# A change to a kernel

A Trainium2 kernel in raw Bass. Each change is traced through the code before it is run; then its result is given, and at the end why.

## The inputs

From the reference program:

~~~python
D_MODEL = 1024
BATCH = 1
SEQ = 512
DEPTH = 2
D_ATTN = 512
ATTN_HEADS = 4
ATTN_QK_DIM = 64
ATTN_V_DIM = 128
Q_BLOCK = 128
REL_BUCKETS = 32
REL_MAX_DISTANCE = 128
SUBLN_EPS = 1e-5
D_HYENA = 512
HYENA_ORDER = 2
HYENA_SHORT_CONV = 3
N_DIRS = 2
FILTER_BANDS = 16
FILTER_EMB = 2 * FILTER_BANDS + 1
FILTER_WIDTH = 64
FAST_DECAY_PCT = 0.3
SLOW_DECAY_PCT = 1.5
DECAY_TARGET = 1e-2
NORM_EPS = 1e-6
FILTER_CH = N_DIRS * HYENA_ORDER * D_HYENA
W_IN_COLS = 4 * D_ATTN + 4 * D_HYENA + 2 * D_MODEL
GDN_HEADS = 4
GDN_DK = 128
GDN_DV = 128
GDN_CHUNK = 64
CONV_K = 4
MLA_HEADS = 8
MLA_Q_LORA = 384
MLA_KV_LORA = 256
MLA_NOPE = 128
MLA_ROPE = 64
MLA_DV = 128
ROPE_THETA = 10000.0
LRU_WIDTH = 512
LRU_BLOCKS = 8
LRU_BW = LRU_WIDTH // LRU_BLOCKS
RG_C = 8.0
RMS_EPS = 1e-6
L2_EPS = 1e-6
GDN_WIDTH = GDN_HEADS * GDN_DV
MLA_WIDTH = MLA_HEADS * MLA_DV
MIX_WIDTH = GDN_WIDTH + MLA_WIDTH + LRU_WIDTH
MLA_QK = MLA_NOPE + MLA_ROPE
IN_WIDTH = sum(IN_SPLITS)
def setup_inputs(seed=0):
    out = dict(first_inputs(seed))
    for name, value in second_inputs(seed + 1).items():
        if name != "x":
            out[name + "_2"] = value
    return out
def setup_inputs(seed=0):
    import zlib
    import numpy as np
    out = dict(_drawn_inputs(seed))
    spreads = {}
    factors = {'conv_b': 6.359,
     'flt_b1': 3.507,
     'flt_b2': 2.712,
     'flt_freq': 8.0,
     'norm_gain_2': 8.0,
     'gdn_out_norm_2': 8.0,
     'mla_q_norm_2': 8.0,
     'mla_kv_norm_2': 8.0,
     'lru_conv_b_2': 4.9,
     'lru_b_r_2': 27.911,
     'lru_b_i_2': 8.0,
     'final_norm_2': 26.775}
    for name, (base, spread) in spreads.items():
        noise = np.random.default_rng([zlib.crc32(name.encode()), seed]).standard_normal(out[name].shape)
        drawn = base * np.exp(spread * noise) if base else spread * noise
        out[name] = __import__('jax').numpy.asarray(drawn.astype(out[name].dtype))
    for name, factor in factors.items():
        out[name] = (out[name] * factor).astype(out[name].dtype)
    return out
~~~

## The kernel

This version passes the check below. Parts that the changes do not touch are left out, as marked.

~~~python
import math
from contextlib import ExitStack
import numpy as np
import concourse.bass as bass
from concourse import mybir
ALU = mybir.AluOpType
ACT = mybir.ActivationFunctionType
AX = mybir.AxisListType
F32 = mybir.dt.float32
F32R = mybir.dt.float32r
P = 128
S = 512
D = 1024
KT = D // P
NT = S // P
DEPTH = 2
# ... lines 17 to 30 left out
MH = 8
# ... lines 32 to 44 left out
SPLIT = ("u", "q", "k", "v", "za", "zh", "gh", "ga", "lx", "gc", "gba", "lz", "mq", "mkv", "gz", "mz",
         "wo", "wo2")
PARTS = {"A0": 0, "M0": 1, "A1": 2, "M1": 3, "B0": 4, "V0": 5, "B1": 6, "V1": 7}
def columns(parts):
    at, n = {}, 0
    for name, k in parts:
        at[name] = n
        n += k
    return at, n
# ... lines 54 to 62 left out
    (0, "ut"): [("q", 0)], (0, "us"): [("q", j) for j in range(1, 4)] + [("k", j) for j in range(4)] + [("v", 0)],
    (0, "iy"): [("v", 1)], (1, "ut"): [("v", 2)],
    (1, "us"): [("v", 3)] + [("za", j) for j in range(4)] + [("zh", 0), ("zh", 1)],
}
BESIDE_ATTENTION = [[("gh", n)] if n < KT else [("ph", n - KT)] for n in range(H * NT)]
BESIDE_LATENT = [[] for _ in range(MH * NT)]
for _h in range(1, MH):
    BESIDE_LATENT[NT * _h] = [("mz", _h - 1)]
# ... lines 71 to 76 stand in the diff
        return [(kind, l, o, n) for n in range(8)]
    for l in range(DEPTH):
        jobs += [("ss", f"A{l}")] if l else []
        for j in range(12):
            jobs += [("mlp", l, j // 2)] if j in (0, 2, 4) else []
            jobs += [("u", l, j)]
            turn, tbs = FILTERS_AFTER.get(j, (0, ()))
            jobs += [("flt", l, turn, tb, d) for tb in tbs for d in range(DIRS)]
# ... lines 85 to 92 left out
        todo = [(h, i) for h in range(H) for i in range(NT)]
        for n, (h, i) in enumerate(todo):
            if n == 0:
                jobs += [("s", l, h, i, 0), ("s", l, h, i, 1)]
            if n + 1 < len(todo):
                jobs += [("s", l, *todo[n + 1], 0), ("s", l, *todo[n + 1], 1)]
            jobs += [(g, l, j) for g, j in BESIDE_ATTENTION[n]]
            jobs += [("wt", l, h, i)] + ([("o", l, h - 1)] if i == 0 and h else [])
        jobs += [("ga", l, 0), ("o", l, H - 1)]
# ... lines 102 to 110 stand in the diff
        jobs += [("lb", l, j) for j in range(8)] + [("gN", l)]
        jobs += [("gB", l, h, r) for h in range(H) for r in (1, 0)] + [("mkv", l, j) for j in range(3)]
        jobs += [(g, l, tt) for tt in range(NT) for g in ("kk", "qk")] + [(g, l, tt) for g in ("kN", "vN")
                                                                          for tt in range(NT)]
        jobs += [("qs", l), ("ks", l)] + [("X0", l, tt) for tt in range(NT)]
        for n in range(1, len(LEVELS)):
            jobs += ([("qr", l, n - 3)] if n >= 3 else []) + [("P", l, n, tt) for tt in range(NT)]
            jobs += [(g, l, n, tt) for tt in range(NT) for g in (("dXT", "dX") if n < len(LEVELS) - 1 else ("dXT",))]
        jobs += [("qr", l, 3)] + [(g, l, tt) for tt in range(NT) for g in ("w", "u_")]
        for ck in range(NC_):
            jobs += [("vn", l, ck), ("qn", l, ck)] + ([("su", l, ck)] if ck < NC_ - 1 else []) + [("oc", l, ck)]
        jobs += [("kn", l, h) for h in range(MH)] + [("on", l)]
        jobs += [("vv", l, h) for h in range(MH)] + [("nb", l, h) for h in range(H)]
        todo = [(h, i) for h in range(MH) for i in range(NT)]
        for n, (h, i) in enumerate(todo):
            jobs += ([("ms", l, h, i), ("ms", l, *todo[1])] if n == 0 else [])
            jobs += ([("ms", l, *todo[n + 2])] if n + 2 < len(todo) else [])
# ... lines 128 to 135 stand in the diff
    for job in psum_plan():
        g, l, n = job[0], job[1], job[-1]
        if g in SPLIT:
            split.append(job)
        if g == "wo2":
            direct.append((job, job))
        elif g in per and n % per[g] == 0:
            direct.append((job, (g, l, n + per[g] - 1)))
    return split, direct
def load_order():
    at = {job: n for n, job in enumerate(psum_plan())}
    split, direct = weight_chunks()
    todo = [(-9, "layer", 0), (-7, "transforms", 0), (-6, "bias rows", 0)]
    todo += [(at[split[n - 4]] + 0.1 if n >= 4 else -10 if n < 2 else -8, "split", n) for n in range(len(split))]
    for n in range(len(direct)):
        todo.append((-5 if n < 2 else at[direct[n - 2][1]] + 0.2, "direct", n))
    for l in range(DEPTH):
        todo += [(at["flt", l, 0, 3, 1] + 0.3, "filter weights", l), (at["u", l, 9] + 0.3, "park", l),
                 (at["iy", l, 0, 3] + 0.3, "unpark", l),
                 (at["iy", l, 1, 3] + 0.3, "bias", l), (at["os", l, H - 1] + 0.3, "x in", f"A{l}"),
                 (at["ps", l] + 0.3, "x out", f"A{l}"), (at["mo", l, MH - 1] + 0.4, "x in", f"B{l}")]
        if l:
            todo += [(at["os", l - 1, H - 1] + 0.4, "layer", l), (at["wo2", l - 1, KT - 1] + 0.3, "x out", f"B{l - 1}")]
    todo += [(at["ps", DEPTH - 1] + 0.2, "gate blocks", 0), (at["mo", 0, MH - 1] + 0.3, "gate blocks", 1)]
    return [what for _, *what in sorted(todo)]
NORMS = {"A0": 0, "A1": 1, "B0": 2, "B1": 3, "F": 4}
LV = len(LEVELS)
STEPS = {
    "ones": (), "relb": (H,), "sq": (5, KT), "h": (5, KT), "h_hi": (8, KT), "h_lo": (8, KT // 2), "h_lo_odd": (8, KT // 2),
    "post": (DEPTH, KT), "x": (DEPTH, KT // 2), "x_odd": (DEPTH, KT // 2),
    "lam_sums": (DEPTH, 2), "lam_exp": (DEPTH,), "uc_mid": (DEPTH, 12),
    "lmax": (DEPTH, H, NT, 2), "exp": (DEPTH, H, NT, 2), "w": (DEPTH, H, NT), "o_sq": (DEPTH, H), "ya": (DEPTH, H),
    "mlp_arg": (DEPTH, 3), "mlp_sb": (DEPTH, 3), "decay": (DEPTH, ORDERS, 4), "pq1": (DEPTH, ORDERS, 4),
    "hg": (DEPTH, ORDERS), "yeo": (DEPTH, ORDERS, 4), "z_out": (DEPTH, ORDERS, 4), "zh_used": (DEPTH, 4),
    "ga_sig": (DEPTH, 2), "gh_sig": (DEPTH, 2), "gated": (DEPTH, KT), "post_sq": (DEPTH, KT),
# ... lines 171 to 177 left out
    "mmax": (DEPTH, MH, NT), "mp": (DEPTH, MH, NT), "mixed": (DEPTH, 12),
}
def program(nc, t):
    ctx = ExitStack()
    with ctx:
# ... lines 183 to 195 left out
        ones = sb("ones", [P, P])
# ... lines 197 to 209 left out
        def region(plan):
            at, n = {}, 0
            for name, size in plan:
                at[name] = n
                n += size
            assert n <= ARENA, n
            return at
        def view(at, name, *shape):
            n = int(np.prod(shape))
            a = arena[:, at[name]:at[name] + n]
# ... lines 220 to 223 left out
        HYENA = 16640
# ... lines 225 to 250 left out
        def tiles8(at):
            return arena[:, at:at + KT * S].rearrange("p (k s) -> p k s", k=KT)
        rb = region([("oa", 2048), ("oc", 2048), ("mq", 1536), ("mkv", 1024), ("kr", 512), ("v", 2048), ("lt", 2048),
                     ("kbe", 2048), ("XT", 2048), ("X", 2048), ("q", 2048), ("k", 2048), ("qg", 2048), ("at", 2048),
# ... lines 255 to 261 left out
        dtm, ltm = view(rb, "at", 4, H, P), view(rb, "lt", 4, H, P)
# ... lines 263 to 274 left out
        qn, kn = view({"qn": rb["lt"]}, "qn", MH, S), view({"kn": rb["XT"]}, "kn", MH, S)
        vn, PT = view({"vn": rb["q"]}, "vn", MH, S), view({"PT": rb["qg"]}, "PT", 2, 4, S)
        ob, pm = view({"ob": rb["Pm"]}, "ob", MH, S), view(rb, "spare", 3, S)
        zm, zg = qn, kn
        xs = {"A0": tiles8(HYENA), "A1": tiles8(HYENA), "B0": tiles8(HYENA), "B1": tiles8(rb["q"]), "F": tiles8(rb["q"])}
        hs = {"A0": tiles8(HYENA + KT * S), "B1": tiles8(rb["q"] + KT * S)}
        hs.update({"A1": hs["A0"], "B0": hs["A0"], "F": hs["B1"]})
        lu, lr, li, la, lbb = (view(rb, n, 4, S) for n in ("lt", "XT", "X", "qg", "at"))
# ... lines 283 to 299 left out
        PLACE = {job: (n % 8, n // 8 + 1) for n, job in enumerate(psum_plan())}
# ... lines 301 to 312 left out
        SPLIT_AT = {job: n for n, job in enumerate(split)}
        DIRECT_AT = {first: n for n, (first, last) in enumerate(direct)}
# ... lines 315 to 326 left out
        def after(name, *index):
            return steps[name], count(name, *index)
        def bank(*job):
            return banks[PLACE[job][0]]
        def filled(*job):
            return bank_full[PLACE[job][0]]
# ... lines 333 to 340 left out
        def _(sp):
            for half in range(2):
                k = slice(4 * half, 4 * half + 4)
                sp.dma_start(xs["A0"][:, k, :], t["xT"].rearrange("(k p) s -> p k s", p=P)[:, k, :]).then_inc(x_first[half], 16)
            for dst, src in ((con[:, :], t["con"]),
                             (colA[:, :, :], t["colA"]), (colB[:, :, :], t["colB"]), (sel[:, :], t["sel"]), (heads4[:, :, :], t["heads4"])):
                sp.dma_start(dst, src).then_inc(const_in, 16)
            for kind, n in load_order():
# ... lines 349 to 357 left out
                elif kind == "layer":
# ... lines 359 to 362 left out
                    for dst, src in ((mlpw[0:EMB, 0, :], t["w1"][n]), (mlpw[:, 1, :], t["w2"][n]),
                                     (mlpw[:, 2, :], t["w3"][n]), (mlpc[:, :], t["mlpc"][n]),
                                     (lamv[:, :, :], t["lamv"][n].partition_broadcast(P))):
                        sp.dma_start(dst, src).then_inc(layer_in, 16)
# ... lines 367 to 391 left out
                elif kind == "gate blocks":
                    sp.wait_ge(*(full("mo", n - 1, MH - 1) if n else full("ps", DEPTH - 1)))
                    sp.dma_start(lw[:, :, :, :], t["lru_w"][n]).then_inc(lru_in, 16)
                elif kind == "x in":
                    l = int(n[1])
                    if n[0] == "A":
                        sp.wait_ge(*after("ya", l, H - 1))
                    else:
                        sp.wait_ge(*full("mo", l, MH - 1))
                    if n == "A0":
                        sp.dma_start(xs["A1"], t["xT"].rearrange("(k p) s -> p k s", p=P)).then_inc(x_in, 16)
                    else:
                        sp.wait_ge(x_out, 16 * NORMS[n])
                        sp.dma_start(xs["B1"] if n[0] == "B" else xs[n], t["x_park"]).then_inc(x_in, 16)
                elif kind == "x out":
                    l = int(n[1])
                    if n[0] == "A":
                        sp.wait_ge(*after("x", l, KT // 2 - 1))
                        sp.wait_ge(*after("x_odd", l, KT // 2 - 1))
                    else:
                        sp.wait_ge(*read("wo2", l, KT - 1))
                    sp.dma_start(t["x_park"], xs["A1"] if n[0] == "A" else xs["B1"]).then_inc(x_out, 16)
            for k in range(0, KT, 2):
                sp.wait_ge(*after("h", "F", k + 1))
                sp.dma_start(t["out"].rearrange("(k p) s -> p k s", p=P)[:, k:k + 2, :],
                             hs["F"][:, k:k + 2, :]).then_inc(out_done, 16)
            sp.wait_ge(out_done, 16 * KT // 2)
        @block.tensor
        def _(pe):
            mm = nc.tensor.matmul
            order = iter(psum_plan())
            def take(*job):
                assert next(order) == job, job
                n, turn = PLACE[job]
                if turn > 1:
                    pe.wait_ge(bank_read[n], turn - 1)
                return banks[n]
            def direct_w(first, kt):
                n = DIRECT_AT[first]
                pe.wait_ge(direct_in[n % 2], 16 * (n // 2 + 1))
                return wdir[:, n % 2, :].rearrange("p (j k n) -> p j k n", k=kt, n=P) if kt in (2, 4, 8) \
                    else wdir[:, n % 2, 0:2 * kt * P].rearrange("p (j k n) -> p j k n", k=kt, n=P)
            def split_tile(*job, parts=None, ps=None):
                n = SPLIT_AT[job]
                wd = width(job)
                hi, lo = (part[:, n % 2, 0:KT * wd].rearrange("p (k n) -> p k n", k=KT) for part in (w_hi, w_lo))
                begun = ps is not None
                if not begun:
                    ps = take(*job)
                pe.wait_ge(hi_done, n + 1)
                for k in range(KT):
                    if parts:
                        pe.wait_ge(*after("h_hi", PARTS[parts], k))
                    mm(ps[0:wd, 0:S], hi[:, k, :].bitcast(F32R), h_hi[:, k, :].bitcast(F32R), start=k == 0 and not begun,
                       stop=False)
                if parts:
                    pe.wait_ge(lo_done, n + 1)
                    for k in range(KT):
                        mm(ps[0:wd, 0:S], lo[:, k, :].bitcast(F32R), h_hi[:, k, :].bitcast(F32R), start=False, stop=False)
                for k in range(KT):
                    if parts:
                        pe.wait_ge(*after("h_lo_odd" if k % 2 else "h_lo", PARTS[parts], k // 2))
                    ins = mm(ps[0:wd, 0:S], hi[:, k, :].bitcast(F32R), h_lo[:, k, :].bitcast(F32R), start=False,
                             stop=bool(parts) and k == KT - 1)
                if not parts:
                    pe.wait_ge(lo_done, n + 1)
                    for k in range(KT):
                        ins = mm(ps[0:wd, 0:S], lo[:, k, :].bitcast(F32R), h_hi[:, k, :].bitcast(F32R), start=False,
                                 stop=k == KT - 1)
                ins.then_inc(filled(*job), 1)
            def column_sums(job, tiles):
                ps = take(*job)
                for n, (src, wait) in enumerate(tiles):
# ... lines 465 to 470 stand in the diff
            pe.wait_ge(bias_in, 32)
            for h in range(H):
                for half in range(2):
                    job = ("bias", h, half)
                    ps = take(*job)
                    pe.wait_ge(*after("relb", h))
                    mm(ps[:, :], relw[:, h, :], onehot[:, half * 512:half * 512 + 512], start=True, stop=True).then_inc(filled(*job), 1)
            for l in range(DEPTH):
                ph = f"A{l}"
                if l:
                    column_sums(("ss", ph), [(hs[ph][:, k, :], ("sq", ph, k)) for k in range(KT)])
                def network(n):
                    ps = take("mlp", l, n)
                    if n == 0:
                        pe.wait_ge(layer_in, 16 * 5 * (l + 1))
                        pe.wait_ge(ztab_in, 16 * (l + 1))
                        mm(ps[0:FW, 0:S], mlpw[0:EMB, 0, :], ztab, start=True, stop=True).then_inc(filled("mlp", l, n), 1)
                    else:
                        pe.wait_ge(*after("mlp_sb", l, n - 1))
                        mm(ps[0:FW, 0:S], mlpw[:, n, :], aT[0:FW, :], start=True, stop=True).then_inc(filled("mlp", l, n), 1)
                def filters(o, tb):
                    for d in range(DIRS):
                        ps = take("flt", l, o, tb, d)
                        mm(ps[:, 0:512], aT[0:FW, tb:S:RES],
                           fwo[:, d, :], start=True, stop=True).then_inc(filled("flt", l, o, tb, d), 1)
                def tile(g, j):
                    if g in SPLIT:
                        split_tile(g, l, j)
                        return
                    per, kt, src = {"pa": (2, 4, za), "ph": (2, 4, uc)}[g]
                    ps = take(g, l, j)
                    w = direct_w((g, l, j - j % per), kt)
                    for k in range(kt):
                        ins = mm(ps[:, 0:S], w[:, j % per, k, :], src[:, k, :], start=k == 0, stop=k == kt - 1)
                    ins.then_inc(filled(g, l, j), 1)
                def filter_spectrum(o):
# ... lines 507 to 509 left out
                    for n, sums in enumerate(FS_SUMS):
                        ps = take("fs", l, o, n)
                        for k, (m, pm_, r) in enumerate(sums):
                            ins = mm(ps[:, 0:512], dft[:, m, :], pq[:, pm_, r, :], start=k == 0, stop=k == len(sums) - 1)
                        ins.then_inc(filled("fs", l, o, n), 1)
                def signal_spectrum(o):
                    for n, (part, r) in enumerate(US_SUMS):
                        ps = take("us", l, o, n)
                        mm(ps[:, 0:512], dft[:, 4 * part + r, :], uN[:, r, :], start=True,
                           stop=True).then_inc(filled("us", l, o, n), 1)
                network(0)
                for j in range(12):
                    if j in (2, 4):
                        network(j // 2)
                    split_tile("u", l, j, parts=None if j else ph)
# ... lines 525 to 533 left out
                for o in range(ORDERS):
# ... lines 535 to 539 left out
                    for tb in range(4):
                        ps = take("ut", l, o, tb)
                        for ct in range(4):
                            ins = nc.tensor.transpose(ps[:, ct * P:(ct + 1) * P], uc[:, ct, tb:S:RES], ident)
                        ins.then_inc(filled("ut", l, o, tb), 1)
# ... lines 545 to 552 left out
                    out = [take("iy", l, o, ct) for ct in range(4)]
                    for r in (0, 2, 1, 3):
                        pe.wait_ge(*after("yeo", l, o, (0, 2, 1, 3).index(r)))
                        for ct in range(4):
                            for part in range(2):
                                ins = mm(out[ct][:, r * P:(r + 1) * P], YEO[:, r, part, ct * P:(ct + 1) * P],
                                         idft[:, r, part, :], start=part == 0, stop=part == 1)
                            if r == RES - 1:
                                ins.then_inc(filled("iy", l, o, ct), 1)
# ... lines 562 to 564 left out
                for h in range(H):
                    ps = take("vt", l, h)
# ... lines 567 to 569 left out
                    ins.then_inc(filled("vt", l, h), 1)
                for j in range(2, 4):
                    tile("zh", j)
                def scores(h, i):
                    for cc in range(2):
                        ps = take("s", l, h, i, cc)
                        mm(ps[:, 0:S], qA[64 * cc:64 * cc + 64, h, i * P:(i + 1) * P],
                                    kA[64 * cc:64 * cc + 64, h, :], start=True, stop=True).then_inc(filled("s", l, h, i, cc), 1)
                def turn_w(h, i):
                    ps = take("wt", l, h, i)
# ... lines 580 to 582 left out
                    ins.then_inc(filled("wt", l, h, i), 1)
                def values(h):
                    ps = take("o", l, h)
                    pe.wait_ge(*read("wt", l, h, NT - 1))
                    for kb in range(NT):
                        ins = mm(ps[:, 0:S], vA[:, h, kb * P:(kb + 1) * P], WT[:, h % 2, kb, :],
                                 start=kb == 0, stop=kb == NT - 1)
                    ins.then_inc(filled("o", l, h), 1)
# ... lines 591 to 593 left out
                for n, (h, i) in enumerate(todo):
# ... lines 595 to 603 left out
                tile("ga", 0)
                values(H - 1)
                for h in range(H):
                    for j in BEFORE_HEAD_NORM[h]:
                        tile("ga", j)
                    column_sums(("os", l, h), [(tmp[:, h % 2, :], ("o_sq", l, h))])
                for j in BEFORE_HEAD_NORM[H]:
                    tile("ga", j)
# ... lines 612 to 623 stand in the diff
                        return
                    per, kt, src = {"qn": (2, 3, cq), "qr": (2, 3, cq), "kn": (4, 2, ckv)}[g]
                    ps = take(g, l, j)
                    w = direct_w((g, l, j - j % per), kt)
                    for k in range(kt):
                        ins = mm(ps[:, 0:S], w[:, j % per, k, :], src[:, k, :], start=k == 0, stop=k == kt - 1)
                    ins.then_inc(filled(g, l, j), 1)
                def row_sums(job, srcs, waits):
                    ps = take(*job)
                    for n, src in enumerate(srcs):
                        pe.wait_ge(*after(*waits[n]))
                        ins = mm(ps[0:H, 0:S], onecol[:, H - 1 - n:2 * H - 1 - n], src, start=n == 0, stop=n == H - 1)
                    ins.then_inc(filled(*job), 1)
                for j in range(4):
                    split_tile("lx", l, j, parts=None if j else ph)
                for j in range(4):
                    tile("gc", j)
                pe.wait_ge(lru_in, 16 * (l + 1))
                for j in range(4):
                    for gate in range(2):
                        ps = take("lg", l, j, gate)
                        pe.wait_ge(*read("lx", l, j))
                        for b in range(2):
                            ins = mm(ps[64 * b:64 * b + 64, 0:S], lw[64 * b:64 * b + 64, gate, j, 0:64],
                                     lu[64 * b:64 * b + 64, j, :], start=True, stop=True)
                        ins.then_inc(filled("lg", l, j, gate), 1)
                for j in range(4, 8):
                    tile("gc", j)
                tile("gba")
                for j in range(8, 12):
                    tile("gc", j)
# ... lines 655 to 661 left out
                for j in range(8):
                    ps = take("lb", l, j)
                    if j % 4 == 0:
                        pe.wait_ge(*after("l2_inv", l, j // 4))
                    mm(ps[:, 0:S], sel[:, (j % 4) * P:(j % 4 + 1) * P], (row_q, row_k)[j // 4],
                       start=True, stop=True).then_inc(filled("lb", l, j), 1)
                ps = take("gN", l)
# ... lines 669 to 674 left out
                ins.then_inc(filled("gN", l), 1)
                for h in range(H):
                    for r in (1, 0):
                        ps = take("gB", l, h, r)
                        mm(ps[:, 0:S], sel[:, h * P:(h + 1) * P], gates[:, r, :], start=True, stop=True).then_inc(filled("gB", l, h, r), 1)
# ... lines 680 to 683 left out
                for tt in range(NT):
                    for kind, other in (("kk", kB), ("qk", qB)):
                        ps = take(kind, l, tt)
                        for h in range(H):
                            ins = mm(ps[:, h * P:(h + 1) * P], kB[:, h, tt * P:(tt + 1) * P],
                                     other[:, h, tt * P:(tt + 1) * P], start=True, stop=True)
                        ins.then_inc(filled(kind, l, tt), 1)
                for kind, src in (("kN", kB), ("vN", vB)):
                    for tt in range(NT):
                        ps = take(kind, l, tt)
                        for h in range(H):
                            ins = nc.tensor.transpose(ps[:, h * P:(h + 1) * P], src[:, h, tt * P:(tt + 1) * P], ident)
                        ins.then_inc(filled(kind, l, tt), 1)
                column_sums(("qs", l), [(cqs[:, j, :], ("cq_sq", l, j)) for j in range(3)])
                column_sums(("ks", l), [(cqs[:, j, :], ("cq_sq", l, 3 + j)) for j in range(2)])
                for tt in range(NT):
                    ps = take("X0", l, tt)
# ... lines 701 to 703 left out
                    ins.then_inc(filled("X0", l, tt), 1)
                for n in range(1, len(LEVELS)):
# ... lines 706 to 709 left out
                    for tt in range(NT):
                        ps = take("P", l, n, tt)
                        pe.wait_ge(*(after("Mt", l, tt) if n == 1 else after("Mt_next", l, n - 2, tt)))
                        pe.wait_ge(*(read("dX", l, n - 1, tt) if n > 1 else read("X0", l, tt)))
                        for h in range(H):
                            ins = mm(ps[:, h * P:(h + 1) * P], Mt[:, tt, h, :], X[:, tt, h, :], start=True, stop=True)
                        ins.then_inc(filled("P", l, n, tt), 1)
                    for tt in range(NT):
                        pe.wait_ge(*read("P", l, n, tt))
                        pe.wait_ge(*(read("dXT", l, n - 1, tt) if n > 1 else after("XT0", l, tt)))
                        ps = take("dXT", l, n, tt)
                        for h in range(H):
                            ins = mm(ps[:, h * P:(h + 1) * P], Pm[:, tt, h, :], XT[:, tt, h, :], start=True, stop=True)
                        ins.then_inc(filled("dXT", l, n, tt), 1)
                        if n < len(LEVELS) - 1:
                            ps = take("dX", l, n, tt)
                            for h in range(H):
                                ins = mm(ps[:, h * P:(h + 1) * P], XT[:, tt, h, :], Pm[:, tt, h, :],
                                         start=True, stop=True)
                            ins.then_inc(filled("dX", l, n, tt), 1)
# ... lines 730 to 732 left out
                for tt in range(NT):
                    pe.wait_ge(*read("dXT", l, len(LEVELS) - 1, tt))
                    ps = take("w", l, tt)
                    for h in range(H):
                        ins = mm(ps[:, h * P:(h + 1) * P], kbe[:, tt, h, :], XT[:, tt, h, :], start=True, stop=True)
                    ins.then_inc(filled("w", l, tt), 1)
                    ps = take("u_", l, tt)
                    for h in range(H):
                        ins = mm(ps[:, h * P:(h + 1) * P], XT[:, tt, h, :], vb[:, tt, h, :], start=True, stop=True)
                    ins.then_inc(filled("u_", l, tt), 1)
# ... lines 743 to 745 left out
                for ck in range(NC_):
# ... lines 747 to 749 left out
                    ps = take("vn", l, ck)
                    for h in range(H):
                        ins = mm(ps[part, h * P:(h + 1) * P], wT[:, tt, h, part], st[:, ck % 2, h, :],
                                 start=True, stop=True)
                    ins.then_inc(filled("vn", l, ck), 1)
                    tile("qn", ck)
                    pe.wait_ge(*read("vn", l, ck))
                    if ck < NC_ - 1:
                        ps = take("su", l, ck)
                        for h in range(H):
                            ins = mm(ps[:, h * P:(h + 1) * P], kg[part, tt, h, :], vnew[part, tt % 2, h, :],
                                     start=True, stop=True)
                        ins.then_inc(filled("su", l, ck), 1)
                    ps = take("oc", l, ck)
                    for h in range(H):
                        mm(ps[:, h * CH:(h + 1) * CH], st[:, ck % 2, h, :], qg[:, h, ck * CH:(ck + 1) * CH],
                           start=True, stop=False)
                        ins = mm(ps[:, h * CH:(h + 1) * CH], vnew[part, tt % 2, h, :], dtm[part, tt, h, part],
                                 start=False, stop=True)
                    ins.then_inc(filled("oc", l, ck), 1)
                pe.wait_ge(*after("ckv_norm", l, 1))
                for h in range(MH):
                    tile("kn", h)
                row_sums(("on", l), [onsq[:, h, :] for h in range(H)], [("on_sq", l, h) for h in range(H)])
                for h in range(MH):
                    ps = take("vv", l, h)
                    w = direct_w(("vv", l, h - h % 4), 2)
                    for tt in range(NT):
                        for k in range(2):
                            ins = mm(ps[:, tt * P:(tt + 1) * P], ckv[:, k, tt * P:(tt + 1) * P], w[:, h % 4, k, :],
                                     start=k == 0, stop=k == 1)
                    ins.then_inc(filled("vv", l, h), 1)
                for h in range(H):
                    ps = take("nb", l, h)
                    if h == 0:
                        pe.wait_ge(*after("on_inv", l))
                    mm(ps[:, 0:S], sel[:, h * P:(h + 1) * P], row_q, start=True, stop=True).then_inc(filled("nb", l, h), 1)
                def mscores(h, i):
                    n = (i + 1) * P
                    off = ROPE * (h % 2)
                    ps = take("ms", l, h, i)
                    mm(ps[:, 0:n], qn[:, h, i * P:(i + 1) * P], kn[:, h, 0:n], start=True, stop=False)
                    mm(ps[:, 0:n], qr[off:off + ROPE, h // 2, i * P:(i + 1) * P], kr[off:off + ROPE, 0:n],
                                start=False, stop=True).then_inc(filled("ms", l, h, i), 1)
                def mturn(h, i):
                    ps = take("mt", l, h, i)
# ... lines 796 to 798 left out
                    ins.then_inc(filled("mt", l, h, i), 1)
                def mvalues(h):
                    ps = take("mo", l, h)
                    pe.wait_ge(*read("mt", l, h, NT - 1))
                    for kb in range(NT):
                        ins = mm(ps[:, kb * P:S], vn[:, h, kb * P:(kb + 1) * P], PT[:, h % 2, kb, kb * P:S],
                                 start=kb == 0, stop=kb == NT - 1)
                    ins.then_inc(filled("mo", l, h), 1)
                todo = [(h, i) for h in range(MH) for i in range(NT)]
                pe.wait_ge(*read("vv", l, MH - 1))
                mscores(*todo[0])
                mscores(*todo[1])
                for n, (h, i) in enumerate(todo):
                    if n + 2 < len(todo):
                        mscores(*todo[n + 2])
                    for g, j in BESIDE_LATENT[n]:
                        tile(g, j)
                    mturn(h, i)
                    if i == 0 and h:
                        mvalues(h - 1)
                mvalues(MH - 1)
# ... lines 820 to 834 stand in the diff
            steps_done = [0]
            def link(ins):
                steps_done[0] += 1
                ins.then_inc(act_step, 1)
                act.wait_ge(act_step, steps_done[0])
            act.dma_start(onehot, t["onehot"]).then_inc(bias_in, 16)
            act.dma_start(relb[:, :], t["rel_bias"]).then_inc(bias_in, 16)
            def split_weights(n):
# ... lines 843 to 849 left out
            def parts_hi(ph, src, wait):
                for k in range(KT):
                    act.wait_ge(*wait(k))
                    a(h_hi[:, k, :].bitcast(F32R), src[:, k, :], ACT.Copy).then_inc(up("h_hi", PARTS[ph], k), 1)
            def squares(ph, x_done):
                for k in range(KT):
                    if ph in ("B1", "F"):
                        await_split("wo2", NORMS[ph] - 3, k)
                    act.wait_ge(*x_done(k))
                    a(hs[ph][:, k, :], xs[ph][:, k, :], ACT.Square).then_inc(up("sq", ph, k), 1)
                    act.wait_ge(*after("sq", ph, k))
# ... lines 861 to 864 left out
            act.wait_ge(*after("ones"))
            squares("A0", lambda k: (x_first[k // 4], 16))
            root(("ss", "A0"), D, EPS6)
# ... lines 868 to 873 left out
            for l in range(DEPTH):
                ph = f"A{l}"
                ca = lambda name, n=0: colA[:, l, COL_A[name] + n:COL_A[name] + n + 1]
                if l:
                    squares(ph, lambda k: after("x_odd" if k % 2 else "x", l - 1, k // 2))
                    root(("ss", ph), D, EPS6)
                parts_hi(ph, hs[ph], lambda k: after("h", ph, k))
# ... lines 881 to 929 left out
                def signal_twos(o):
                    act.wait_ge(*after("hg", l, 1))
                    for n, (part, r) in enumerate(US_SUMS):
# ... lines 933 to 995 left out
                for n, (h, i) in enumerate(todo):
# ... lines 997 to 1010 left out
                for h in range(H):
                    for sq in ((0, 1), (2,), (3,), ())[h]:
                        if sq >= 2:
                            act.wait_ge(*full("os", l, sq - 2))
                        a(tmp[:, sq % 2, :], oA[:, sq, :], ACT.Square).then_inc(up("o_sq", l, sq), 1)
                        act.wait_ge(*after("o_sq", l, sq))
# ... lines 1017 to 1026 left out
                parts_hi(f"M{l}", PA, lambda k: after("gated", l, k))
                for j in range(KT):
                    await_split("wo", l, j)
                    a(PH[:, j, :], bank("wo", l, j)[:, 0:S], ACT.Copy).then_inc(release("wo", l, j), 1)
                    act.wait_ge(*read("wo", l, j))
                    a(hs["A0"][:, j, :], PH[:, j, :], ACT.Square).then_inc(up("post_sq", l, j), 1)
                root(("ps", l), D, EPS6)
            for l in range(DEPTH):
                ph = f"B{l}"
                cb = lambda name, n=0: colB[:, l, COL_B[name] + n:COL_B[name] + n + 1]
                squares(ph, lambda k: read("wo2", l - 1, k) if l else
                        after("x_odd" if k % 2 else "x", DEPTH - 1, k // 2))
                root(("ss", ph), D, EPS6)
                parts_hi(ph, hs[ph], lambda k: after("h", ph, k))
# ... lines 1041 to 1047 left out
                def conv_mid(j):
                    await_split("gc", l, j)
                    a(gqkv(j), bank("gc", l, j)[:, 0:S], ACT.Identity, scale=cb("gw", 36 + j),
# ... lines 1051 to 1064 left out
                for j in range(4):
                    await_split("lx", l, j)
                    a(lu[:, j, :], bank("lx", l, j)[:, 0:S], ACT.Identity, scale=cb("lw", 12 + j),
# ... lines 1068 to 1073 left out
                for j in range(4):
                    for gate, dst, bcol in ((0, lr, "br"), (1, li, "bi")):
                        act.wait_ge(*full("lg", l, j, gate))
                        a(dst[:, j, :], bank("lg", l, j, gate)[:, 0:S], ACT.Sigmoid, bias=cb(bcol, j)).then_inc(release("lg", l, j, gate), 1)
# ... lines 1078 to 1102 left out
                for j in range(12):
                    act.wait_ge(*read("gc", l, j))
# ... lines 1105 to 1136 left out
                for j in range(5):
                    if j == 3:
                        act.wait_ge(*full("qs", l))
                    src = cq[:, j, :] if j < 3 else ckv[:, j - 3, :]
                    a(cqs[:, j % 3, :], src, ACT.Square).then_inc(up("cq_sq", l, j), 1)
# ... lines 1142 to 1177 left out
                for h in range(MH):
                    keep(("kn", l, h), kn[:, h, :])
                row_root(("on", l), row_q, P)
                for h in range(MH):
                    keep(("vv", l, h), vn[:, h, :])
                act.wait_ge(*after("qr_sb", l, 3))
                todo = [(h, i) for h in range(MH) for i in range(NT)]
# ... lines 1185 to 1192 left out
                def mkeep(h, i):
                    act.wait_ge(*full("mt", l, h, i))
                    if i == 0 and h >= 2:
                        act.wait_ge(*full("mo", l, h - 2))
# ... lines 1197 to 1199 left out
                def keep_values(h):
                    act.wait_ge(*full("mo", l, h))
                    a(ob[:, h, :], bank("mo", l, h)[:, 0:S], ACT.Copy).then_inc(release("mo", l, h), 1)
                mexps(*todo[0])
                mexps(*todo[1])
                for n, (h, i) in enumerate(todo):
                    if n + 2 < len(todo):
                        mexps(*todo[n + 2])
                    for g, j in BESIDE_LATENT[n]:
                        keep((g, l, j), (zm if g == "mz" else zg)[:, j, :])
# ... lines 1210 to 1215 left out
                keep_values(MH - 1)
                keep(("mz", l, MH - 1), zm[:, MH - 1, :])
                a(zm[:, 4:8, :], zm[:, 4:8, :], ACT.Silu).then_inc(up("z_silu", l, 2), 1)
                parts_hi(f"V{l}", ob, lambda k: after("mixed", l, 4 + k))
            squares("F", lambda k: read("wo2", DEPTH - 1, k))
            root(("ss", "F"), D, EPS6)
        @block.vector
        def _(dve):
# ... lines 1224 to 1229 left out
            link(v.memset(ones[:, :], 1.0))
            link(v.memset(onecol[:, :], 0.0))
            link(v.memset(onecol[:, H - 1:H], 1.0))
            for n, val in enumerate((1e-6, 1e-5, 0.0, 1.0, 1.0)):
                link(v.memset(small[:, n:n + 1], val))
            v.memset(relw[:, :, :], 0.0).then_inc(up("ones",), 1)
            dve.wait_ge(*after("ones",))
# ... lines 1237 to 1243 left out
            def lo_odd(ph, src):
                for k in range(1, KT, 2):
                    dve.wait_ge(*after("h_hi", PARTS[ph], k))
                    v.tensor_tensor(h_lo[:, k, :].bitcast(F32R), src[:, k, :], h_hi[:, k, :],
                                    ALU.subtract).then_inc(up("h_lo_odd", PARTS[ph], k // 2), 1)
            def norm_in(ph, gain):
                dve.wait_ge(*read("ss", ph))
                recip()
                for k in range(KT):
                    v.scalar_tensor_tensor(hs[ph][:, k, :], xs[ph][:, k, :], gain(k), rs[:, :], ALU.mult, ALU.mult).then_inc(up("h", ph, k), 1)
                if ph != "F":
                    lo_odd(ph, hs[ph])
            for l in range(DEPTH):
                ph = f"A{l}"
# ... lines 1258 to 1414 left out
                for n, (h, i) in enumerate(todo):
# ... lines 1416 to 1422 left out
                        v.tensor_tensor(PH[:, j, :], bank("ph", l, j)[:, 0:S], PH[:, j, :], ALU.mult).then_inc(release("ph", l, j), 1)
# ... lines 1424 to 1431 left out
                for j in range(KT):
                    dve.wait_ge(*full("pa", l, j))
                    dve.wait_ge(*after("ga_sig", l, j // 4))
                    v.tensor_tensor(PA[:, j, :], bank("pa", l, j)[:, 0:S], PA[:, j, :], ALU.mult).then_inc(release("pa", l, j), 1)
                    dve.wait_ge(*read("pa", l, j))
                    dve.wait_ge(*read("ph", l, j))
                    v.tensor_tensor(PA[:, j, :], PA[:, j, :], PH[:, j, :], ALU.add).then_inc(up("gated", l, j), 1)
                lo_odd(f"M{l}", PA)
# ... lines 1440 to 1442 left out
                for k in range(KT):
                    v.scalar_tensor_tensor(PH[:, k, :], PH[:, k, :], ca("post", k), rs[:, :], ALU.mult,
                                           ALU.mult).then_inc(up("post", l, k), 1)
                    if k % 2:
                        dve.wait_ge(*after("post", l, k - 1))
                        v.tensor_tensor(xs["A0"][:, k - 1, :], xs["A0"][:, k - 1, :], PH[:, k - 1, :],
# ... lines 1449 to 1459 left out
            for l in range(DEPTH):
                ph = f"B{l}"
                cb = lambda name, n=0: colB[:, l, COL_B[name] + n:COL_B[name] + n + 1]
                norm_in(ph, lambda k: cb("norm", k))
                for j in range(4):
                    dve.wait_ge(*after("lx_mid", l, j))
                    ps = bank("lx", l, j)
                    for tap in (2, 1, 0):
# ... lines 1468 to 1470 left out
                        if tap == 0:
                            ins.then_inc(release("lx", l, j), 1)
                            dve.wait_ge(*read("lx", l, j))
                        else:
                            link(ins)
                def conv(j):
                    dve.wait_ge(*after("gc_mid", l, j))
                    ps = bank("gc", l, j)
                    for tap in (2, 1, 0):
# ... lines 1480 to 1482 left out
                        if tap == 0:
                            ins.then_inc(release("gc", l, j), 1)
                            dve.wait_ge(*read("gc", l, j))
# ... lines 1486 to 1533 left out
                for n, row in enumerate((row_q, row_k)):
# ... lines 1535 to 1663 left out
                todo = [(h, i) for h in range(MH) for i in range(NT)]
# ... lines 1665 to 1682 left out
                for n, (h, i) in enumerate(todo):
# ... lines 1684 to 1686 left out
                for j in range(8):
# ... lines 1688 to 1691 left out
                    else:
                        dve.wait_ge(*read("mo", l, j - 4))
                        v.tensor_tensor(ob[:, j - 4, :], ob[:, j - 4, :], zm[:, j - 4, :], ALU.mult).then_inc(up("mixed", l, j), 1)
                dve.wait_ge(*after("z_silu", l, 2))
                for j in range(4, MH):
                    dve.wait_ge(*read("mo", l, j))
                    v.tensor_tensor(ob[:, j, :], ob[:, j, :], zm[:, j, :], ALU.mult).then_inc(up("mixed", l, 4 + j), 1)
                lo_odd(f"V{l}", ob)
                dve.wait_ge(x_in, 16 * (DEPTH + l + 1))
                for k in range(KT):
                    dve.wait_ge(*full("wo2", l, k))
                    v.tensor_tensor(xs["F"][:, k, :], xs["F"][:, k, :], bank("wo2", l, k)[:, 0:S], ALU.add).then_inc(release("wo2", l, k), 1)
                    dve.wait_ge(*read("wo2", l, k))
            norm_in("F", lambda k: colB[:, 0, COL_B["fin"] + k:COL_B["fin"] + k + 1])
        @block.gpsimd
        def _(pool):
            starts = {}
            for l in range(DEPTH):
                for ph, src, job in ((f"A{l}", hs[f"A{l}"], ("u", l, 0)), (f"M{l}", PA, ("wo", l, 0)),
                                     (f"B{l}", hs[f"B{l}"], ("lx", l, 0)), (f"V{l}", ob, ("wo2", l, 0))):
                    starts[SPLIT_AT[job] + 2] = ph, src
# ... lines 1713 to 1718 left out
            def add_odd(l):
                for k in range(1, KT, 2):
                    pool.wait_ge(*after("post", l, k))
                    nc.gpsimd.tensor_tensor(xs["A0"][:, k, :], xs["A0"][:, k, :], PH[:, k, :],
                                            ALU.add).then_inc(up("x_odd", l, k // 2), 1)
            for n in range(len(split)):
                for l in range(DEPTH):
                    if n == SPLIT_AT["mz", l, 0] + 2:
                        next_blocks(l)
                    if n in starts and starts[n][0] == ("A1", "B0")[l]:
                        add_odd(l)
                if n in starts:
                    ph, src = starts[n]
                    for k in range(0, KT, 2):
                        pool.wait_ge(*after("h_hi", PARTS[ph], k))
                        nc.gpsimd.tensor_tensor(h_lo[:, k, :].bitcast(F32R), src[:, k, :], h_hi[:, k, :],
# ... lines 1735 to 1758 left out
def transforms():
# ... lines 1760 to 1762 left out
    for r in range(RES):
        n = RES * np.arange(P) + r
        th = np.pi * ((2 * k[None, :] + 1) * n[:, None] % (4 * S)) / (2 * S)
        for part, m in enumerate((np.cos(th), -np.sin(th))):
# ... lines 1767 to 1770 left out
def constants(t):
# ... lines 1772 to 1775 left out
    for n, s in enumerate(LEVELS):
# ... lines 1777 to 1786 left out
def kernel(**inputs):
# ... lines 1788 to 1793 left out
    def table(*parts):
        return np.stack([np.concatenate([cols(f(l)) for f in parts], 1) for l in range(DEPTH)], 1)
    w2 = x["w_in_2"]
    widths = (512, 512, 512, 4, 4, 512, QL, KVL, ROPE, 1024, 512, 512)
    cut = dict(zip(("gq", "gk", "gv", "gb", "ga", "gz", "mq", "mkv", "mkr", "mz", "lx", "lz"),
# ... lines 1799 to 1802 left out
    cut["gc"] = np.concatenate([cut["gq"], cut["gk"], cut["gv"]], -1)
    first = dict(zip(("q", "k", "v", "za", "u", "zh", "ga", "gh"),
                     np.split(x["w_in"], np.cumsum((512, 512, 512, 512, 1536, 512, 1024))[:].tolist(), axis=-1)))
    uq = x["mla_w_uq_2"].reshape(DEPTH, QL, MH, P + ROPE)
    ukv = x["mla_w_ukv_2"].reshape(DEPTH, KVL, MH, 2 * P)
    whole = {**cut, **{g: first[g] for g in ("q", "k", "v", "za", "u", "zh", "gh")}}
    whole["ga_"] = first["ga"]
    whole.update(pa=x["w_pa"], ph=x["w_ph"], wo=x["w_out"], qn=uq[..., :P].reshape(DEPTH, QL, -1),
                 qr=uq[..., P:].reshape(DEPTH, QL, -1), kn=ukv[..., :P].reshape(DEPTH, KVL, -1),
                 vv=ukv[..., P:].reshape(DEPTH, KVL, -1))
    whole["wo2"] = np.concatenate([x["w_out_2"][:, 1536:], x["w_out_2"][:, :1536]], 1)
    def chunk(g, l, n, tiles=1, rows=slice(None)):
        w = whole["ga_" if g == "ga" else g][l][rows, n * P:(n + tiles) * P]
        w = w.reshape(w.shape[0] // P, P, tiles, -1).transpose(1, 2, 0, 3).reshape(P, -1)
        return np.pad(w, ((0, 0), (0, CHUNK - w.shape[1])))
    split, direct = weight_chunks()
    w_split = np.stack([chunk(job[0], job[1], job[2] if len(job) > 2 else 0,
                              rows=slice(D, 2 * D) if job[0] == "wo2" else slice(None)) for job in split])
    w_direct = np.stack([chunk(a[0], a[1], a[2], b[2] - a[2] + 1,
                               rows=slice(0, D) if a[0] == "wo2" else slice(None)) for a, b in direct])
    lru = np.zeros((DEPTH, P, 2, 4, ROPE), np.float32)
    for g, n in enumerate(("lru_w_r_2", "lru_w_i_2")):
# ... lines 1825 to 1861 left out
~~~

## The check

Each version is built for the chip and then run in the instruction-level simulator with its race detector on. The run must end, and the outputs must be finite and agree with the reference within bounds. A version can fail by a data race, a semaphore race, a deadlock, NaN or inf, wrong values, a read of memory that it has not written, or a refusal by the build. The simulator fills memory that was never written with NaN and refuses most reads of bytes that still belong to an earlier tile.

## Change 1, to the kernel above

~~~diff
--- before.py
+++ after.py
@@ -71,6 +71,9 @@
 for _h, _n in enumerate((10, 18, 22, 26)):
     BESIDE_LATENT[_n] = [("gz", _h)]
 BEFORE_HEAD_NORM = [(1,), (2,), (3, 4), (5,), (6, 7)]
+LAG = 2
+def with_sums(tiles, sums):
+    return tiles[:LAG + 1] + [sums] + tiles[LAG + 1:]
 def psum_plan():
     jobs = [("ss", "A0")] + [("bias", h, half) for h in range(H) for half in range(2)]
     def transform(kind, l, o):
@@ -102,9 +105,10 @@
         for h in range(H):
             jobs += [("ga", l, j) for j in BEFORE_HEAD_NORM[h]] + [("os", l, h)]
         jobs += [("ga", l, j) for j in BEFORE_HEAD_NORM[H]]
-        jobs += [(g, l, j) for g in ("pa", "wo") for j in range(KT)] + [("ps", l)]
+        jobs += [("pa", l, j) for j in range(KT)] + with_sums([("wo", l, j) for j in range(KT)], ("ps", l))
     for l in range(DEPTH):
-        jobs += [("ss", f"B{l}")] + [("lx", l, j) for j in range(4)] + [("gc", l, j) for j in range(4)]
+        jobs += [] if l else [("ss", "B0")]
+        jobs += [("lx", l, j) for j in range(4)] + [("gc", l, j) for j in range(4)]
         jobs += [("lg", l, j, gate) for j in range(4) for gate in range(2)]
         jobs += [("gc", l, j) for j in range(4, 8)] + [("gba", l)] + [("gc", l, j) for j in range(8, 12)]
         jobs += [("lz", l, j) for j in range(4)] + [("l2", l, 0), ("mq", l, 0), ("l2", l, 1), ("mq", l, 1), ("mq", l, 2)]
@@ -128,8 +132,8 @@
             jobs += [(g, l, j) for g, j in BESIDE_LATENT[n]]
             jobs += [("mt", l, h, i)] + ([("mo", l, h - 1)] if i == 0 and h else [])
         jobs += [("mo", l, MH - 1)]
-        jobs += [("mz", l, MH - 1)] + [("wo2", l, j) for j in range(KT)]
-    return jobs + [("ss", "F")]
+        jobs += [("mz", l, MH - 1)] + with_sums([("wo2", l, j) for j in range(KT)], ("ss", "B1" if l == 0 else "F"))
+    return jobs
 def weight_chunks():
     split, direct = [], []
     per = {"pa": 2, "ph": 2, "qr": 2, "qn": 2, "kn": 4, "vv": 4}
@@ -465,6 +469,11 @@
                     pe.wait_ge(*after(*wait))
                     ins = mm(ps[:, 0:S], ones[:, :], src, start=n == 0, stop=n == len(tiles) - 1)
                 ins.then_inc(filled(*job), 1)
+            def column_sum(ps, job, src, wait, n):
+                pe.wait_ge(*after(*wait))
+                ins = mm(ps[:, 0:S], ones[:, :], src, start=n == 0, stop=n == KT - 1)
+                if n == KT - 1:
+                    ins.then_inc(filled(*job), 1)
             pe.wait_ge(*after("ones"))
             column_sums(("ss", "A0"), [(hs["A0"][:, k, :], ("sq", "A0", k)) for k in range(KT)])
             pe.wait_ge(const_in, 16 * NCONST)
@@ -612,12 +621,18 @@
                 pe.wait_ge(*after("ya", l, H - 1))
                 for j in range(KT):
                     tile("pa", j)
-                for j in range(KT):
-                    split_tile("wo", l, j, parts=None if j else f"M{l}")
-                column_sums(("ps", l), [(hs["A0"][:, k, :], ("post_sq", l, k)) for k in range(KT)])
+                for j in range(KT + LAG):
+                    if j < KT:
+                        split_tile("wo", l, j, parts=None if j else f"M{l}")
+                    if j == LAG:
+                        sums = take("ps", l)
+                    if j >= LAG:
+                        k = j - LAG
+                        column_sum(sums, ("ps", l), hs["A0"][:, k, :], ("post_sq", l, k), k)
             for l in range(DEPTH):
                 ph = f"B{l}"
-                column_sums(("ss", ph), [(hs[ph][:, k, :], ("sq", ph, k)) for k in range(KT)])
+                if l == 0:
+                    column_sums(("ss", ph), [(hs[ph][:, k, :], ("sq", ph, k)) for k in range(KT)])
                 def tile(g, j=None):
                     if g in SPLIT:
                         split_tile(*((g, l) if j is None else (g, l, j)))
@@ -820,15 +835,21 @@
                 tile("mz", MH - 1)
                 share = [(oc[:, j, :], ("lz_used", l, 3)) for j in range(4)] + \
                         [(oa[:, j, :], ("mixed", l, j)) for j in range(4)]
-                for j in range(KT):
-                    ps = take("wo2", l, j)
-                    w = direct_w(("wo2", l, j), KT)
-                    for k, (src, wait) in enumerate(share):
-                        if j == 0:
-                            pe.wait_ge(*after(*wait))
-                        mm(ps[:, 0:S], w[:, 0, k, :], src, start=k == 0, stop=False)
-                    split_tile("wo2", l, j, parts=None if j else f"V{l}", ps=ps)
-            column_sums(("ss", "F"), [(hs["F"][:, k, :], ("sq", "F", k)) for k in range(KT)])
+                nxt = "F" if l else "B1"
+                for j in range(KT + LAG):
+                    if j < KT:
+                        ps = take("wo2", l, j)
+                        w = direct_w(("wo2", l, j), KT)
+                        for k, (src, wait) in enumerate(share):
+                            if j == 0:
+                                pe.wait_ge(*after(*wait))
+                            mm(ps[:, 0:S], w[:, 0, k, :], src, start=k == 0, stop=False)
+                        split_tile("wo2", l, j, parts=None if j else f"V{l}", ps=ps)
+                    if j == LAG:
+                        sums = take("ss", nxt)
+                    if j >= LAG:
+                        k = j - LAG
+                        column_sum(sums, ("ss", nxt), hs[nxt][:, k, :], ("sq", nxt, k), k)
         @block.scalar
         def _(act):
             a = nc.scalar.activation
~~~

### Trace

1. The diff, hunk by hunk.
   - Hunk 1 adds `LAG = 2` and `with_sums`, which puts one job after the first three tiles of a list.
   - Hunk 2 moves `("ps", l)` from after `wo` 7 to after `wo` 2 in `psum_plan`, and keeps `("ss", "B0")` only for `l == 0`.
   - Hunk 3 puts `("ss", "B1")` or `("ss", "F")` after `wo2` 2 and drops the trailing `("ss", "F")`.
   - Hunk 4 adds `column_sum`: one matmul into an open bank, with `filled(*job)` incremented at `n == KT - 1`.
   - Hunk 5 interleaves the `wo` tiles with the sums of `hs["A0"]` and limits `column_sums` for `B` phases to `l == 0`.
   - Hunk 6 does the same for `wo2` and `hs[nxt]`.
   - The plan feeds `PLACE` (banks and turns), `weight_chunks`, and, through `at`, the keys of `load_order`.

2. Does the PE take jobs in plan order? `take` asserts `next(order) == job`. In the `wo` loop, j = 0 and 1 take a tile each. j = 2 takes `wo` 2 and then `take("ps", l)`; j = 3 takes `wo` 3, and so on to j = 7. Trips j = 8 and 9 only sum, k = 6 and 7. The plan is `tiles[:3] + [sums] + tiles[3:]`, the same order. In `wo2` the order is also 0, 1, 2, sums, 3 to 7. With `l = 0` the sums job is `B1`, and the next phase no longer takes `ss B1`. With `l = 1` it is `F`. The assert holds.

3. Can the open sum be spoiled by other groups? Let `ps` sit at plan index p, bank p % 8. `wo` 3 to 7 sit at p+1 to p+5, five other banks. The first job to return to bank p % 8 is p+8, taken after the sums are complete. The Trainium skill's PSUM page says that a group's first matmul clears the written bits of its own 2 KiB bank only, so groups in different banks do not clear each other. `start=n == 0` and `stop=n == KT - 1` bracket the eight matmuls once. The same arithmetic serves `wo2`. This closes.

4. Who writes the operands of the sums? `hs["A0"][:, k, :]` is written by ACT: `a(hs["A0"][:, j, :], PH[:, j, :], ACT.Square).then_inc(up("post_sq", l, j), 1)`, and `column_sum` waits `after("post_sq", l, k)`. For `wo2`, `squares` writes `hs[ph][:, k, :]` with `up("sq", ph, k)`, after `await_split("wo2", NORMS[ph] - 3, k)`; NORMS gives 3 - 3 = 0 for `B1` and 4 - 3 = 1 for `F`, matching `nxt`. Names and layers agree, and the operand kinds are those of `column_sums`.

5. Does the lag itself make a PE and ACT cycle? Sum 0 is issued after `wo` 2 and needs `post_sq` 0, which needs `wo` 0 full. Sum 5 follows `wo` 7 and needs `wo` 5 full. Each sum needs only tiles already issued, so PE and ACT alone make no ring. The body of `split_weights` is left out; its place in the ACT order is not shown.

6. The moved job also moves keys in `load_order`. Which entries use them? `at = {job: n for n, job in enumerate(psum_plan())}` and three entries read `at["ps", ...]` or its neighbours:
   - `(at["ps", l] + 0.3, "x out", f"A{l}")`
   - `(at["ps", DEPTH - 1] + 0.2, "gate blocks", 0)`
   - the split loads, `at[split[n - 4]] + 0.1`, whose keys count plan positions around `ps`.

   The list is `sorted(todo)` and one loop of the sync engine walks it: `for kind, n in load_order():`. Its waits are on that engine's own stream, so an entry whose wait is not met holds back every later entry.

7. Numbers for l = 0. Let `wo` 0 be at plan index b.
   - Before the change: `wo` 0 to 7 at b to b+7, `ps` at b+8. `x out A0` has key b+8.3. The `wo` 7 load has key at[`wo` 3] + 0.1 = b+3.1. The loads come first.
   - After the change: `wo` 0, 1, 2 at b, b+1, b+2; `ps` at b+3; `wo` 3 to 7 at b+4 to b+8. `x out A0` has key b+3.3.

   In `split` the `wo` jobs stay consecutive, since `ps` is not in `SPLIT`. So for `wo` j with j at least 4, the n - 4 entry is `wo` j-4:
   - `wo` 4: b + 0.1
   - `wo` 5: b + 1.1
   - `wo` 6: b + 2.1
   - `wo` 7: at[`wo` 3] + 0.1 = b + 4.1

   The load of the `wo` 7 chunk therefore sorts after `x out A0` at b + 3.3.

8. Can `x out A0` proceed without the `wo` 7 chunk? Its branch does `sp.wait_ge(*after("x", l, KT // 2 - 1))` and the same for `x_odd`.
   - The `x_odd` adds wait `after("post", l, k)` up to k = 7.
   - `post` is the DVE product `PH[:, k, :]` by `rs[:, :]`. `PH[:, 7, :]` is ACT's copy of `bank("wo", l, 7)` after `await_split("wo", l, 7)`, and `rs` is the reciprocal root of the `ps` sums. The waits just before that loop (lines 1440 to 1442) are left out, but ACT issues `root(("ps", l), D, EPS6)` only after its eight-tile loop.
   - The `ps` sums signal `filled` only at k = 7, after `pe.wait_ge(*after("post_sq", l, k))` for k = 7, which needs `wo` 7 full.
   - `wo` 7 in `split_tile` does `pe.wait_ge(hi_done, n + 1)`, the split of chunk n, and that needs chunk n in SBUF.
   - Chunk n is loaded by the entry at b + 4.1.

   The load branch itself is left out, but `"split"` entries are in the list that this loop walks, and the branch chain continues with `elif kind == "layer"`.

9. The ring: SP at `x out A0` waits for DVE and GpSimd residual adds; these wait for the `ps` sums; these wait for `wo` 7 on the PE; that waits for the split on ACT; that waits for the load that SP issues next. No timing breaks it, because each link is a semaphore wait and SP's order is fixed when the list is sorted.

10. Remaining places. For l = 1, `gate blocks` 0 at at[`ps`, 1] + 0.2 waits `full("ps", DEPTH - 1)` ahead of the layer-1 `wo` 7 load too, the same kind of ring, met later. For `wo2`, `x out B0` keeps its key at `("wo2", 0, 7)` + 0.3, past the `wo2` split loads, and no entry is keyed to `ss`. So that half has no such cycle. The DVE's `x_in` wait of 16 * 3 for l = 0 is met by loads A0, A1 and B0, keyed to unmoved jobs.

11. Weighing. The plan order, banks and operands hold. The fault is in the derived load order: the first layer's `x out A0` now precedes the `wo` 7 weight load that it depends on. It occurs on every schedule, in layer 0, before any output. The forecast is a hang, with SP, PE, ACT and DVE all waiting.

Verdict before the run: it deadlocks (chance of passing: 3 in 100).

### Result

The version deadlocked.

~~~text
DeadlockException: Deadlock detected!
simulate(): machine quiescent with 56 timeline(s) still parked — deadlock:
  core 0 I-10968: parked on SemWait { wait: SyncWait { sync_type: semaphore, id: 188, ant_name: Some("raw_in1"), wait_mode: sem_ge_imm, wait_value: Some(448), wait_reg: None }, receive_overhead_ns: 8 }
  core 0 I-14308: parked on SemWait { wait: SyncWait { sync_type: semaphore, id: 182, ant_name: Some("bank_read3"), wait_mode: sem_ge_imm, wait_value: Some(26), wait_reg: None }, receive_overhead_ns: 7 }
  core 0 I-17757: parked on SemWait { wait: SyncWait { sync_type: semaphore, id: 191, ant_name: Some("hi_done"), wait_mode: sem_ge_imm, wait_value: Some(56), wait_reg: None }, receive_overhead_ns: 35 }
[cut]
~~~

## Trying a fix

Steps 6 to 9 found it. `raw_in1` at 448 (16 * 28) and `hi_done` at 56 both fit chunk 55, `wo` 7; `bank_read3` at 26 likely awaits `ps`. The message is cut. Both keys, step 10's included, must follow `wo` 7.

~~~diff
--- before.py
+++ after.py
@@ -158,8 +158,8 @@
                  (at["iy", l, 0, 3] + 0.3, "unpark", l),
                  (at["iy", l, 1, 3] + 0.3, "bias", l), (at["os", l, H - 1] + 0.3, "x in", f"A{l}"),
-                 (at["ps", l] + 0.3, "x out", f"A{l}"), (at["mo", l, MH - 1] + 0.4, "x in", f"B{l}")]
+                 (at["wo", l, KT - 1] + 0.3, "x out", f"A{l}"), (at["mo", l, MH - 1] + 0.4, "x in", f"B{l}")]
         if l:
             todo += [(at["os", l - 1, H - 1] + 0.4, "layer", l), (at["wo2", l - 1, KT - 1] + 0.3, "x out", f"B{l - 1}")]
-    todo += [(at["ps", DEPTH - 1] + 0.2, "gate blocks", 0), (at["mo", 0, MH - 1] + 0.3, "gate blocks", 1)]
+    todo += [(at["wo", DEPTH - 1, KT - 1] + 0.2, "gate blocks", 0), (at["mo", 0, MH - 1] + 0.3, "gate blocks", 1)]
     return [what for _, *what in sorted(todo)]
 NORMS = {"A0": 0, "A1": 1, "B0": 2, "B1": 3, "F": 4}
~~~

With `wo` 7 at b+8, its load at b+4.1 precedes `x out` at b+8.3 and `gate blocks` at b+8.2, and the load keyed b+8.1 still precedes both, so the sync engine's order from before the change returns. No count or space changes. The remaining risk is a second fault in the left-out waits or in the interleaved `wo2` half, which the hang hid; the printed waits show none. Chance of passing: 88 in 100.

The patched version passed the check.

The pass bears out the cause: with both keys behind `wo` 7 the ring is gone, and the interleaved sums of `wo` and `wo2` ran clean in the simulator; the patched version was not run on a chip. The patch cures the fault and gives up neither an overlap nor a part of the change. The `gate blocks` line was not tested alone. What `bank_read3` awaits remains a reading of left-out lines.

## Why change 1 failed

The deciding rule comes from the code: `for kind, n in load_order():` serves the sorted entries strictly in turn, so a blocked wait holds back every later load. Before the change `ps` stood behind `wo` 7 in the plan, so its key put `x out` and `gate blocks` 0 after the `wo` 7 load of their layer. A chip would hang too (not run); the Trainium skill's page on hangs names unsatisfiable semaphore waits as a cause.

The trace in hindsight. The forecast was right, with the real cause. Steps 6 to 9 decided it: step 7's keys recount correctly, and step 8 follows the chain from `x out A0` back to the `wo` 7 chunk. Step 8 rested on left-out lines for the load branch and the waits before the `post` loop; the `raw_in1` wait fits the missing load. Step 10's second ring, `gate blocks` 0 in layer 1, was not reached by the failing run; the patched version does not have it, since its key is now `at["wo", DEPTH - 1, KT - 1] + 0.2`. The pass also bears out steps 2 to 5 for the simulator.

To carry over. When a job moves in a plan from which another queue's order is sorted, recompute every key derived from that job, and check that no blocking entry now precedes a load on which its own wait depends.
